# A change to a kernel

A Trainium2 kernel in Tile for eight cores. Each change is traced through the code before it is run; then its result is given, and at the end why.

## The inputs

From the reference program:

~~~python
D_MODEL = 1024
BATCH = 1
SEQ = 1024
DEPTH = 1
N_MIXERS = 2
EXPAND = 2
D_INNER = EXPAND * D_MODEL
SSD_HEAD_DIM = 64
SSD_HEADS = D_INNER // SSD_HEAD_DIM
SSD_GROUPS = 8
SSD_STATE = 128
SSD_CONV = 5
SSD_CHUNK = 128
CONV_DIM = D_INNER + 2 * SSD_GROUPS * SSD_STATE
SSD_IN = D_INNER + CONV_DIM + 2 * SSD_HEADS
POOL_WINDOWS = (2, 4, 8, 16)
POOL_GROUPS = len(POOL_WINDOWS)
POOL_GROUP_DIM = D_INNER // POOL_GROUPS
POOL_IN = 2 * D_INNER
EPS = 1e-6
DT_MIN = 1e-3
DT_MAX = 1e-1
kernel_name = "bidir_ssd_pool_hybrid"
_drawn_inputs = setup_float32
def setup_float32(seed: int = 0) -> dict:
    key = jax.random.key(0)
    ks = jax.random.split(key, 20)
    n_ssd = len(range(0, DEPTH, N_MIXERS))
    n_pool = DEPTH - n_ssd
    f32 = jnp.float32
    x = jax.random.normal(ks[0], (BATCH, SEQ, D_MODEL), f32)
    norm_w = 1.0 + 0.02 * jax.random.normal(ks[1], (DEPTH, D_MODEL), f32)
    ssd_w_in = jax.random.normal(ks[2], (n_ssd, D_MODEL, SSD_IN), f32) * D_MODEL ** -0.5
    ssd_conv_w = jax.random.normal(ks[3], (n_ssd, SSD_CONV, CONV_DIM), f32) * SSD_CONV ** -0.5
    ssd_conv_b = 0.02 * jax.random.normal(ks[4], (n_ssd, CONV_DIM), f32)
    dt0 = jnp.exp(jax.random.uniform(ks[5], (n_ssd, 2, SSD_HEADS), f32,
                                     math.log(DT_MIN), math.log(DT_MAX)))
    ssd_dt_bias = dt0 + jnp.log(-jnp.expm1(-dt0))
    ssd_a_log = jnp.log(jax.random.uniform(ks[6], (n_ssd, 2, SSD_HEADS), f32, 1.0, 16.0))
    ssd_d = 1.0 + 0.1 * jax.random.normal(ks[7], (n_ssd, SSD_HEADS), f32)
    ssd_norm_w = 1.0 + 0.02 * jax.random.normal(ks[8], (n_ssd, D_INNER), f32)
    ssd_w_out = jax.random.normal(ks[9], (n_ssd, D_INNER, D_MODEL), f32) * D_INNER ** -0.5
    pool_w_in = jax.random.normal(ks[10], (n_pool, D_MODEL, POOL_IN), f32) * D_MODEL ** -0.5
    pool_mix_w = jax.random.normal(ks[11], (n_pool, POOL_GROUPS, POOL_GROUP_DIM, POOL_GROUP_DIM),
                                   f32) * POOL_GROUP_DIM ** -0.5
    pool_scale = 1.0 + 0.1 * jax.random.normal(ks[12], (n_pool, D_INNER), f32)
    pool_w_out = jax.random.normal(ks[13], (n_pool, D_INNER, D_MODEL), f32) * D_INNER ** -0.5
    final_norm_w = 1.0 + 0.02 * jax.random.normal(ks[14], (D_MODEL,), f32)
    return {"x": x, "norm_w": norm_w,
            "ssd_w_in": ssd_w_in, "ssd_conv_w": ssd_conv_w, "ssd_conv_b": ssd_conv_b,
            "ssd_dt_bias": ssd_dt_bias, "ssd_a_log": ssd_a_log, "ssd_d": ssd_d,
            "ssd_norm_w": ssd_norm_w, "ssd_w_out": ssd_w_out,
            "pool_w_in": pool_w_in, "pool_mix_w": pool_mix_w, "pool_scale": pool_scale,
            "pool_w_out": pool_w_out, "final_norm_w": final_norm_w}
def setup_float32(seed=0):
    import zlib
    import numpy as np
    out = dict(_drawn_inputs(seed))
    spreads = {}
    factors = {}
    for name, (base, spread) in spreads.items():
        noise = np.random.default_rng([zlib.crc32(name.encode()), seed]).standard_normal(out[name].shape)
        drawn = base * np.exp(spread * noise) if base else spread * noise
        out[name] = __import__('jax').numpy.asarray(drawn.astype(out[name].dtype))
    for name, factor in factors.items():
        out[name] = (out[name] * factor).astype(out[name].dtype)
    return out
def setup_inputs():
    return {k: jnp.asarray(v).astype(jnp.bfloat16) for k, v in setup_float32(0).items()}
~~~

## The kernel

This version passes the check below.

~~~python
from concourse import mybir
import concourse.bass as bass
from concourse.kernels.custom_comms.operand import get_peer_info
from concourse.libnrt import PhysicalAddress, logical_to_physical_core_id
ALL = ("core_a", "core_b", "hbm")
BF = mybir.dt.bfloat16
F32 = mybir.dt.float32
AF = mybir.ActivationFunctionType
OP = mybir.AluOpType
EPS = 1e-6
GROUPS = [list(range(8))]
GATHERS = [(0, 1), (1, 2), (2, 3), (3, 4), (4, 5), (5, 6), (6, 7), (7, 8)]
def input_shard_spec():
    return {
        "ssd_w_out": (None, ALL, None),
        "ssd_norm_w": (None, ALL),
        "final_norm_w": (ALL,),
        "ssd_d": (None, ALL),
        "ssd_dt_bias": (None, None, ALL),
        "ssd_a_log": (None, None, ALL),
    }
def core_at(arm, rank):
    logical = arm.logical - arm.logical % 8 + rank
    return PhysicalAddress.from_phys(logical_to_physical_core_id(logical, arm.node_id_4), node_id=arm.node_id_4)
class Banks:
    def __init__(self, pool, banks):
        self.pool, self.banks, self.n = pool, banks, 0
    def tile(self, shape, dtype, name):
        b = self.banks[self.n % len(self.banks)]
        self.n += 1
        return self.pool.tile(shape, dtype, name=name, tag=f"bank{b}")
def kernel(tc, ins, outs):
    nc = tc.nc
    V, G, S, T, SP = nc.vector, nc.gpsimd, nc.scalar, nc.tensor, nc.sync
    x, win, wout = ins["x"], ins["ssd_w_in"], ins["ssd_w_out"]
    convw, convb = ins["ssd_conv_w"], ins["ssd_conv_b"]
    out = outs[0]
    LNEXP = "natural_log_exp_and_others"
    order = [3, 4, 2, 5, 1, 6, 0, 7]
    forder = [0, 7, 1, 6, 2, 5, 3, 4]
    ck = lambda c: slice(128 * c, 128 * c + 128)
    with (
        tc.sbuf_pool(name="const", bufs=1) as cp,
        tc.sbuf_pool(name="big", bufs=1) as bp,
        tc.sbuf_pool(name="work", bufs=3) as wp,
        tc.sbuf_pool(name="row", bufs=2) as qp,
        tc.psum_pool(name="ps", bufs=1) as ps_pool,
        tc.manual_schedule(),
    ):
        pA, pC = Banks(ps_pool, range(5)), Banks(ps_pool, range(5, 8))
        pO, pY, pP = Banks(ps_pool, [0]), Banks(ps_pool, [1, 2]), Banks(ps_pool, [3, 4])
        pL = Banks(ps_pool, [0, 1, 2])
        ident = cp.tile([128, 128], BF, name="ident")
        masks = cp.tile([128, 2, 128], BF, name="masks")
        smask = cp.tile([128, 2, 128], BF, name="smask")
        ones = cp.tile([128, 128], BF, name="ones")
        epst = cp.tile([128, 1], F32, name="epst")
        nrm = cp.tile([8, 128], BF, name="nrm")
        snrm = cp.tile([2, 128], BF, name="snrm")
        prm = cp.tile([6, 4, 128], BF, name="prm")
        dtb = cp.tile([128, 8], BF, name="dtb")
        alog = cp.tile([128, 8], BF, name="alog")
        drow = cp.tile([128, 4], BF, name="drow")
        xT = bp.tile([128, 8, 1024], BF, name="xT", tag="xT")
        xTn = bp.tile([128, 8, 1024], BF, name="xTn", tag="xTn")
        Wbc = bp.tile([128, 8, 2, 128], BF, name="Wbc", tag="Wbc")
        Wx = bp.tile([128, 8, 256], BF, name="Wx", tag="Wx")
        Wz = bp.tile([128, 8, 256], BF, name="Wz", tag="Wz")
        Wdt64 = bp.tile([128, 8, 2, 32], BF, name="Wdt64")
        Wdt = bp.tile([128, 8, 2, 4], BF, name="Wdt")
        xres = bp.tile([128, 8, 128], BF, name="xres")
        wo = bp.tile([128, 2, 1024], BF, name="wo")
        fnw = bp.tile([128, 128], BF, name="fnw")
        def xload(eng, k):
            eng.dma_start(out=xT[:, k, :], in_=x[0, :, ck(k)], transpose=True)
        V.memset(ones[:], 1.0)
        V.memset(epst[:], EPS)
        mhalf = cp.tile([128, 1], F32, name="mhalf")
        V.memset(mhalf[:], -0.5)
        def tri(dst, op, pat, mult):
            G.affine_select(out=dst, in_=ones[:], pattern=[[pat, 128]], compare_op=op, fill=0.0,
                            base=0, channel_multiplier=mult)
        wv_ = win[0].rearrange("(k p) c -> p k c", p=128)
        wbc_ = win[0, :, 4096:6144].rearrange("(k p) (b c) -> p k b c", p=128, b=2)
        S.preload_act_table_set(LNEXP)
        for k in range(8):
            xload(SP, k)
        G.dma_start(out=nrm[0:8, :], in_=ins["norm_w"][0].rearrange("(k p) -> k p", p=128))
        pid_g = G.partition_id()
        tri(ident[:], OP.is_equal, -1, 1)
        for k in range(0, 8, 2):
            G.dma_start(out=Wx[:, k:k + 2], in_=wv_[:, k:k + 2, bass.ds(pid_g * 256 + 2048, 256)])
        G.dma_start(out=prm[0:5, 0:2, :], in_=convw[0, :, 2048:4096].rearrange("k (b c) -> k b c", b=2)[:, :, bass.ds(pid_g * 128, 128)])
        G.dma_start(out=prm[0:5, 2:4, :], in_=convw[0, :, bass.ds(pid_g * 256, 256)].rearrange("k (t p) -> k t p", p=128))
        G.dma_start(out=prm[5:6, 0:2, :], in_=convb[:, 2048:4096].rearrange("k (b c) -> k b c", b=2)[:, :, bass.ds(pid_g * 128, 128)])
        G.dma_start(out=prm[5:6, 2:4, :], in_=convb[:, bass.ds(pid_g * 256, 256)].rearrange("k (t p) -> k t p", p=128))
        for q, (o, pt, mu) in enumerate(((OP.is_ge, 1, -1), (OP.is_ge, -1, 1))):
            tri(masks[:, q, :], o, pt, mu)
        for q, (o, pt, mu) in enumerate(((OP.is_gt, -1, 1), (OP.is_gt, 1, -1))):
            tri(smask[:, q, :], o, pt, mu)
        pid_s = SP.partition_id()
        SP.dma_start(out=dtb[:], in_=ins["ssd_dt_bias"][0].flatten().unsqueeze(0).to_broadcast([128, 8]))
        SP.dma_start(out=alog[:], in_=ins["ssd_a_log"][0].flatten().unsqueeze(0).to_broadcast([128, 8]))
        SP.dma_start(out=drow[:], in_=ins["ssd_d"][:].to_broadcast([128, 4]))
        SP.dma_start(out=snrm[:], in_=ins["ssd_norm_w"][0].rearrange("(k p) -> k p", p=128))
        SP.dma_start(out=fnw[:], in_=ins["final_norm_w"][:].unsqueeze(0).to_broadcast([128, 128]))
        SP.dma_start(out=wo[:], in_=wout[0].rearrange("(k p) e -> p k e", p=128))
        SP.dma_start(out=xres[:], in_=x[0, :, bass.ds(pid_s * 128, 128)].rearrange("(c p) e -> p c e", p=128))
        pre = [bp.tile([128, 1028], BF, name=f"pre{t}") for t in range(4)]
        for t in range(4):
            G.memset(pre[t][:, 0:2], 0.0)
            G.memset(pre[t][:, 1026:1028], 0.0)
        warm = pC.tile([128, 128], F32, name="warm")
        for _ in range(34):
            T.matmul(warm[:], ones[:], ones[:], start=True, stop=True)
        nps = pC.tile([128, 8], BF, name="nps")
        T.transpose(nps[:], nrm[:], ident[0:8, 0:8])
        ncol = cp.tile([128, 8], F32, name="ncol")
        V.tensor_copy(ncol[:], nps[:])
        gath = [bp.tile([128, 8, q1 - q0, 65], F32, name=f"gath{q0}") for q0, q1 in GATHERS]
        for g in gath[:4]:
            G.memset(g[:], 0.0)
        G.dma_start(out=Wdt64[:], in_=wv_[:, :, 6144:6208].rearrange("p k (d j) -> p k d j", d=2))
        for j in range(2):
            G.dma_start(out=Wbc[:, :, j], in_=wbc_[:, :, j, bass.ds(pid_g * 128, 128)])
        G.dma_start(out=Wz[:], in_=wv_[:, :, bass.ds(pid_g * 256, 256)])
        G.tensor_copy(Wdt[:], Wdt64[:, :, :, bass.ds(pid_g * 4, 4)])
        for g in gath[4:]:
            G.memset(g[:], 0.0)
        accX = {i: pA.tile([128, 512], F32, name=f"accX{i}") for i in (2, 3, 0, 1)}
        dtps = pC.tile([128, 8, 8], F32, name="dtps")
        ssp = pC.tile([128, 8], F32, name="ssp")
        pcol = cp.tile([128, 4, 6], F32, name="pcol")
        pcolb = cp.tile([128, 4, 6], BF, name="pcolb")
        dgw = bp.tile([128, 4, 5, 128], BF, name="dgw", tag="dgw")
        aneg = cp.tile([128, 8], F32, name="aneg")
        sqs = {}
        def dtmm(k):
            for c in range(8):
                T.matmul(dtps[:, c, :], xTn[:, k, ck(c)], Wdt[:, k].rearrange("p a b -> p (a b)"),
                         start=(k == 0 and c == 0), stop=(k == 7), skip_group_check=True)
        def ssmm(k):
            for c in range(8):
                T.matmul(ssp[:, c:c + 1], sqs[k][:, ck(c)], ones[:, 0:1],
                         start=(k == 0 and c == 0), stop=(k == 6), skip_group_check=True)
        for k in range(8):
            sqs[k] = qp.tile([128, 1024], BF, name="sq", tag="sq", bufs=6)
            S.activation(sqs[k][:], xT[:, k, :], AF.Square)
            V.tensor_scalar(xTn[:, k, :], xT[:, k, :], ncol[:, k:k + 1], None, OP.mult)
            if k % 2 == 0 and k >= 2:
                V.tensor_tensor(sqs[k - 2][:], sqs[k - 2][:], sqs[k - 1][:], OP.add)
            for t in range(2):
                for h in range(2):
                    T.matmul(accX[2 * t + h][:], Wx[:, k, 128 * t:128 * t + 128], xTn[:, k, 512 * h:512 * h + 512],
                             start=(k == 0), stop=(k == 7))
            if k % 2 and k >= 3:
                ssmm(k - 3)
        V.tensor_tensor(sqs[6][:], sqs[6][:], sqs[7][:], OP.add)
        for k in range(3):
            dtmm(k)
        ssmm(6)
        for k in range(3, 8):
            dtmm(k)
        rl = cp.tile([128, 8], F32, name="rl")
        rlb = cp.tile([128, 8], BF, name="rlb")
        S.activation(aneg[:], alog[:], AF.Exp)
        V.tensor_scalar(aneg[:], aneg[:], -1.0, None, OP.mult)
        S.activation(rl[:], ssp[:], AF.Ln, scale=1.0 / 1024, bias=epst[:])
        S.activation(rl[:], rl[:], AF.Exp, scale=-0.5)
        V.tensor_copy(rlb[:], rl[:])
        def evac_pre(t, h, ps):
            V.tensor_tensor(pre[t][:, 2 + 512 * h:2 + 512 * h + 512], ps[:], rbc[:, 512 * h:512 * h + 512], OP.mult)
        def bcproj(t, h):
            a = pA.tile([128, 512], F32, name="accbc")
            for k in range(8):
                T.matmul(a[:], Wbc[:, k, t, :], xTn[:, k, 512 * h:512 * h + 512],
                         start=(k == 0), stop=(k == 7))
            return a
        v = cp.tile([128, 8, 8], F32, name="v")
        av = cp.tile([128, 8, 8], F32, name="av")
        dt = cp.tile([128, 8, 8], F32, name="dt")
        dA = cp.tile([128, 8, 8], F32, name="dA")
        ahi = cp.tile([128, 8, 8], BF, name="ahi")
        alo = cp.tile([128, 8, 8], BF, name="alo")
        V.tensor_tensor(v[:], dtps[:], rl[:].unsqueeze(2).to_broadcast([128, 8, 8]), OP.mult)
        V.tensor_tensor(v[:], v[:], dtb[:].unsqueeze(1).to_broadcast([128, 8, 8]), OP.add)
        V.scalar_tensor_tensor(av[:], v[:], -1.0, v[:], OP.mult, OP.max)
        rbc = bp.tile([128, 1024], F32, name="rbc")
        for h in range(2):
            rps = pC.tile([128, 4, 128], F32, name="rps")
            for j in range(4):
                T.matmul(rps[:, j, :], rlb[:, 4 * h + j:4 * h + j + 1].to_broadcast([128, 128]), ident[:], start=True, stop=True)
            (S.copy if h == 0 else V.tensor_copy)(rbc[:, 512 * h:512 * h + 512], rps[:].rearrange("p a b -> p (a b)"))
        pps = pC.tile([128, 4, 6], BF, name="pps")
        for t in range(4):
            T.transpose(pps[:, t, :], prm[:, t, :], ident[0:6, 0:6])
        V.tensor_copy(pcol[:], pps[:])
        V.tensor_copy(pcolb[:], pps[:])
        S.activation(av[:], av[:], AF.Exp, scale=-1.0)
        S.activation(av[:], av[:], AF.Ln, bias=1.0)
        V.scalar_tensor_tensor(dt[:], v[:], 0.0, av[:], OP.max, OP.add)
        V.tensor_tensor(dA[:], dt[:], aneg[:].unsqueeze(1).to_broadcast([128, 8, 8]), OP.mult)
        V.tensor_copy(ahi[:], dA[:])
        V.tensor_tensor(alo[:], dA[:], ahi[:], OP.subtract)
        evac_pre(3, 0, accX[2])
        evac_pre(3, 1, accX[3])
        ax = {0: bcproj(0, 0)}
        scol = cp.tile([128, 2], F32, name="scol")
        res = {}
        Ps = {}
        def re_build(c, eng):
            r = bp.tile([128, 2, 4, 128], BF, name=f"RE{c}", tag=f"M{c}")
            eng.tensor_tensor(r[:], masks[:].unsqueeze(2).to_broadcast([128, 2, 4, 128]),
                              ahi[:, c, :].rearrange("p (d h) -> p d h", d=2).unsqueeze(3).to_broadcast([128, 2, 4, 128]),
                              OP.mult)
            res[c] = r
        eps = {}
        def decay_mm(c, pool=pC):
            r = res[c]
            ep = pool.tile([128, 512], F32, name="ep")
            T.matmul(ep[:], smask[:, 0, :], r[:, 0].rearrange("p h l -> p (h l)"), start=True, stop=False)
            T.matmul(ep[:], smask[:, 1, :], r[:, 1].rearrange("p h l -> p (h l)"), start=False, stop=True)
            eps[c] = ep
        def decay_exp(c):
            P = bp.tile([128, 4, 128], BF, name=f"P{c}")
            S.activation(P[:].rearrange("p h l -> p (h l)"), eps[c][:], AF.Exp)
            Ps[c] = P
        smp = pC.tile([128, 192], F32, name="smp")
        sme = cp.tile([128, 192], F32, name="sme")
        wv = cp.tile([128, 8, 4, 4], F32, name="wv")
        decx = bp.tile([128, 6, 8, 64], BF, name="decx")
        xs = {}
        def decays():
            for q, (lt, j0) in enumerate(((masks[:, 0, :], 0), (masks[:, 1, :], 4), (smask[:, 0, :], 0), (smask[:, 1, :], 4))):
                o = smp[:, 32 * q:32 * q + 32].rearrange("p (c h) -> p c h", h=4)
                T.matmul(o, lt, ahi[:, :, j0:j0 + 4], start=True, stop=False)
                T.matmul(o, lt, alo[:, :, j0:j0 + 4], start=False, stop=True)
            dco = smp[:, 128:192].rearrange("p (i j) -> p i j", j=8)
            T.matmul(dco[:, :, 0:4], ones[:], ahi[:, :, 0:4], start=True, stop=False)
            T.matmul(dco[:, :, 0:4], ones[:], alo[:, :, 0:4], start=False, stop=True)
            for i in range(8):
                T.matmul(dco[:, i, 4:8], ones[:], ahi[:, 7 - i, 4:8], start=True, stop=False)
                T.matmul(dco[:, i, 4:8], ones[:], alo[:, 7 - i, 4:8], start=False, stop=True)
            S.activation(sme[:], smp[:], AF.Exp)
        def xs_expand(c, copy):
            w_ = bp.tile([128, 4, 4, 64], BF, name=f"xs{c}")
            copy(w_[:], wv[:, c].unsqueeze(3).to_broadcast([128, 4, 4, 64]))
            xs[c] = w_
        def dec_expand(i):
            G.tensor_copy(decx[:, i - 1], sme[:, 128 + 8 * i:136 + 8 * i].unsqueeze(2).to_broadcast([128, 8, 64]))
        def dgwb(t):
            G.tensor_tensor(dgw[:, t], ident[:].unsqueeze(1).to_broadcast([128, 5, 128]),
                            pcolb[:, t, 0:5].unsqueeze(2).to_broadcast([128, 5, 128]), OP.mult)
        evac_pre(2, 0, accX[0])
        evac_pre(2, 1, accX[1])
        cva = [bp.tile([128, 1024], BF, name=f"cva{k}") for k in range(5)]
        def tap(k, eng):
            src, w = pre[3][:, k:k + 1024], pcol[:, 3, k:k + 1]
            if eng is S:
                S.activation(cva[k][:], src, AF.Copy, scale=w)
            else:
                V.tensor_scalar(cva[k][:], src, w, None, OP.mult)
        for t in (2, 0, 1):
            dgwb(t)
        decays()
        ax[1] = bcproj(0, 1)
        tap(1, S)
        tap(3, S)
        for k in (0, 2, 4):
            tap(k, V)
        G.tensor_copy(wv[:, :, 0:2, :], dt[:].rearrange("p c (d h) -> p c d h", d=2))
        G.tensor_tensor(wv[:, :, 2:4, :], dt[:].rearrange("p c (d h) -> p c d h", d=2),
                        sme[:, 64:128].rearrange("p (d c h) -> p c d h", d=2, h=4), OP.mult)
        V.tensor_tensor(cva[0][:], cva[0][:], cva[2][:], OP.add)
        V.tensor_tensor(cva[0][:], cva[0][:], cva[4][:], OP.add)
        evac_pre(0, 0, ax[0])
        evac_pre(0, 1, ax[1])
        for k in (1, 3):
            V.tensor_tensor(cva[0][:], cva[0][:], cva[k][:], OP.add)
        for i in range(4):
            xs_expand(forder[i], G.tensor_copy)
        for i in range(1, 7):
            dec_expand(i)
        for n in range(2, 5):
            re_build(order[n], G)
        for i in (6, 7):
            xs_expand(forder[i], G.tensor_copy)
        act = bp.tile([128, 4, 1024], BF, name="act")
        cpss = {}
        def conv(t, h):
            cps = pA.tile([128, 512], F32, name="cps")
            for k in range(5):
                T.matmul(cps[:], dgw[:, t, k, :], pre[t][:, 512 * h + k:512 * h + k + 512],
                         start=(k == 0), stop=(k == 4))
            cpss[t, h] = cps
        cvc = [bp.tile([128, 512], BF, name=f"cvc{k}") for k in range(5)]
        def conv_c1():
            for k in range(5):
                V.tensor_scalar(cvc[k][:], pre[1][:, 512 + k:1024 + k], pcol[:, 1, k:k + 1], None, OP.mult)
            for a, b in ((0, 1), (2, 3), (0, 2), (0, 4)):
                V.tensor_tensor(cvc[a][:], cvc[a][:], cvc[b][:], OP.add)
            cpss[1, 1] = cvc[0]
        def silu(t, h):
            S.activation(act[:, t, 512 * h:512 * h + 512], cpss[t, h][:], AF.Silu, bias=pcol[:, t, 5:6])
        BT, CT = act[:, 0, :], act[:, 1, :]
        Drow = drow[:].unsqueeze(2).to_broadcast([128, 4, 64])
        Bn = bp.tile([128, 8, 128], BF, name="Bn", tag="Wbc")
        cbs = bp.tile([128, 8, 128], BF, name="cbs")
        cbm = bp.tile([128, 8, 2, 128], BF, name="cbm")
        zt = bp.tile([128, 8, 256], BF, name="zt", tag="Wx")
        xd = bp.tile([128, 8, 4, 64], BF, name="xd")
        Hs = bp.tile([128, 8, 512], BF, name="Hs")
        Pm, zps, xns = {}, {}, {}
        def bnat(h):
            bps = pC.tile([128, 4, 128], BF, name="bps")
            for j in range(4):
                T.transpose(bps[:, j, :], BT[:, ck(4 * h + j)], ident[:])
            S.copy(Bn[:, 4 * h:4 * h + 4, :], bps[:])
        def cbmat(h):
            cb = pC.tile([128, 4, 128], F32, name="cb")
            for j in range(4):
                T.matmul(cb[:, j, :], BT[:, ck(4 * h + j)], CT[:, ck(4 * h + j)], start=True, stop=True)
            S.copy(cbs[:, 4 * h:4 * h + 4, :], cb[:])
        def cbmask(h):
            V.tensor_tensor(cbm[:, 4 * h:4 * h + 4], cbs[:, 4 * h:4 * h + 4, :].unsqueeze(2).to_broadcast([128, 4, 2, 128]),
                            masks[:].unsqueeze(1).to_broadcast([128, 4, 2, 128]), OP.mult)
        def mix(c):
            m = bp.tile([128, 2, 4, 128], BF, name=f"M{c}", tag=f"M{c}")
            V.tensor_tensor(m[:], Ps[c][:].unsqueeze(1).to_broadcast([128, 2, 4, 128]),
                            cbm[:, c].unsqueeze(2).to_broadcast([128, 2, 4, 128]), OP.mult)
            Pm[c] = m
        def zproj(n):
            zp = pA.tile([128, 256], F32, name="zp")
            for k in range(8):
                T.matmul(zp[:], xTn[:, k, ck(order[n])], Wz[:, k, :], start=(k == 0), stop=(k == 7))
            zps[n] = zp
        def zsilu(n):
            c = order[n]
            S.activation(zt[:, c, :], zps[n][:], AF.Silu, scale=rl[:, c:c + 1])
        def xscale(c):
            xps = pC.tile([128, 2, 128], BF, name="xps")
            for t in range(2):
                T.transpose(xps[:, t, :], act[:, 2 + t, ck(c)], ident[:])
            xn = bp.tile([128, 256], BF, name=f"xn{c}")
            S.copy(xn[:], xps[:].rearrange("p a b -> p (a b)"))
            V.tensor_tensor(
                xs[c][:], xn[:].rearrange("p (h q) -> p h q", h=4).unsqueeze(1).to_broadcast([128, 4, 4, 64]),
                xs[c][:], OP.mult)
            xns[c] = xn
        def dscale(c):
            G.tensor_tensor(xd[:, c], xns[c][:].rearrange("p (h q) -> p h q", h=4), Drow, OP.mult)
        def state(i, bank=pA):
            sp = bank.tile([128, 512], F32, name="sp")
            T.matmul(sp[:, 0:256], Bn[:, i, :], xs[i][:, 2].rearrange("p h q -> p (h q)"), start=True, stop=True)
            T.matmul(sp[:, 256:512], Bn[:, 7 - i, :], xs[7 - i][:, 3].rearrange("p h q -> p (h q)"), start=True, stop=True)
            if i == 0:
                S.copy(Hs[:, 1, :], sp[:])
            else:
                tmp = wp.tile([128, 512], BF, name="tmp", tag="tmp")
                V.tensor_tensor(tmp[:], Hs[:, i, :], decx[:, i - 1].rearrange("p a b -> p (a b)"), OP.mult)
                V.tensor_tensor(Hs[:, i + 1, :], tmp[:], sp[:], OP.add)
        conv(2, 0)
        silu(2, 0)
        conv(2, 1)
        silu(2, 1)
        re_build(order[0], V)
        re_build(order[1], V)
        ax[2] = bcproj(1, 0)
        sps = pC.tile([128, 2], BF, name="sps")
        T.transpose(sps[:], snrm[:], ident[0:2, 0:2])
        V.tensor_copy(scol[:], sps[:])
        for t in range(2):
            V.tensor_scalar(wo[:, t, :], wo[:, t, :], scol[:, t:t + 1], None, OP.mult)
        S.activation(act[:, 3, :], cva[0][:], AF.Silu, bias=pcol[:, 3, 5:6])
        xs_expand(forder[4], S.copy)
        conv(0, 0)
        xscale(0)
        xscale(7)
        silu(0, 0)
        evac_pre(1, 0, ax[2])
        conv(0, 1)
        silu(0, 1)
        xscale(1)
        xscale(6)
        xs_expand(forder[5], S.copy)
        ax[3] = bcproj(1, 1)
        bnat(0)
        bnat(1)
        evac_pre(1, 1, ax[3])
        conv_c1()
        zproj(0)
        zsilu(0)
        state(0)
        xscale(2)
        xscale(5)
        conv(1, 0)
        silu(1, 0)
        state(1)
        silu(1, 1)
        xscale(3)
        xscale(4)
        zproj(1)
        zsilu(1)
        state(2)
        cbmat(0)
        cbmat(1)
        zproj(2)
        zsilu(2)
        zproj(3)
        zsilu(3)
        state(3)
        for n in range(2):
            dscale(order[n])
        re_build(order[5], G)
        for n in range(2, 4):
            dscale(order[n])
        re_build(order[6], G)
        for n in range(4, 6):
            dscale(order[n])
        re_build(order[7], G)
        for n in range(6, 8):
            dscale(order[n])
        cbmask(0)
        cbmask(1)
        zproj(4)
        zsilu(4)
        zproj(5)
        zsilu(5)
        zproj(6)
        zsilu(6)
        zproj(7)
        zsilu(7)
        S.preload_act_table_set(LNEXP)
        state(4)
        state(5)
        yT = bp.tile([128, 8, 2, 128], BF, name="yT", tag="Wz")
        part = bp.tile([128, 8, 8, 128], BF, name="part", tag="xTn")
        recv = bp.tile([128, 8, 8, 128], BF, name="recv", tag="xT")
        hs = bp.tile([128, 8, 65], F32, name="hs")
        pieces = [(n, 1) for n in range(8)]
        st = {}
        def stA(n, bank=pO):
            c = order[n]
            yo = bank.tile([128, 2, 4, 64], F32, name="yo")
            lo, hi = (0 if c > 0 else 1), (2 if c < 7 else 1)
            if c > 0:
                T.matmul(yo[:, 0].rearrange("p h q -> p (h q)"), CT[:, ck(c)], Hs[:, c, 0:256], start=True, stop=True)
            if c < 7:
                T.matmul(yo[:, 1].rearrange("p h q -> p (h q)"), CT[:, ck(c)], Hs[:, 7 - c, 256:512], start=True, stop=True)
            tt = wp.tile([128, 2, 4, 64], BF, name="tt", tag="tt")
            ev = sme[:, 0:64].rearrange("p (d c h) -> p c d h", d=2, h=4)[:, c]
            V.tensor_tensor(tt[:, lo:hi], yo[:, lo:hi], ev[:, lo:hi].unsqueeze(3).to_broadcast([128, hi - lo, 4, 64]), OP.mult)
            adds = [tt[:, d] for d in range(lo, hi)]
            adds.append(xd[:, c])
            if 2 <= n < 7:
                u = wp.tile([128, 4, 64], BF, name="u", tag="u")
                G.tensor_tensor(u[:], adds[0], adds[1], OP.add)
                if len(adds) == 3:
                    G.tensor_tensor(u[:], u[:], adds[2], OP.add)
                adds = [u[:]]
            st[n] = adds
        def stM(n):
            c = order[n]
            yp = pY.tile([128, 256], F32, name="yp")
            for d in range(2):
                for h in range(4):
                    T.matmul(yp[:, 64 * h:64 * h + 64], Pm[c][:, d, h, :], xs[c][:, d, h, :],
                             start=(d == 0 and h == 0), stop=False, skip_group_check=True)
            st[n] = (st[n], yp)
        def stB(n):
            c = order[n]
            adds, yp = st[n]
            for a in adds[::-1]:
                T.matmul(yp[:], ident[:], a.rearrange("p h q -> p (h q)"), start=False, stop=(a is adds[0]), skip_group_check=True)
            yg = wp.tile([128, 256], BF, name="yg", tag="yg")
            V.tensor_tensor(yg[:], yp[:], zt[:, c, :], OP.mult)
            st[n] = yg
        def stS(n):
            yg = st[n]
            ysq = wp.tile([128, 256], BF, name="ysq", tag="ysq")
            ss = wp.tile([128, 1], F32, name="ss", tag="ss")
            S.activation(ysq[:], yg[:], AF.Square, accum_out=ss[:])
            G.tensor_scalar(ss[:], ss[:], 1.0 / 256, EPS, OP.mult, OP.add)
            G.tensor_tensor(ss[:], ss[:], mhalf[:], OP.pow)
            st[n] = (yg, ss)
        def stC(n):
            yg = st[n][0] if isinstance(st[n], tuple) else st[n]
            ytp = pC.tile([128, 2, 128], BF, name="ytp")
            for t in range(2):
                T.transpose(ytp[:, t, :], yg[:, 128 * t:128 * t + 128], ident[:])
            S.copy(yT[:, n], ytp[:])
        def stD(n, e, half=None):
            w, o = (4, 4 * e) if half is None else (2, 4 * e + 2 * half)
            pp = (pL if n == 7 else pP).tile([128, w, 128], F32, name="pp")
            for t in range(2):
                T.matmul(pp[:].rearrange("p r e -> p (r e)"), yT[:, n, t, :], wo[:, t, 128 * o:128 * (o + w)], start=(t == 0), stop=(t == 1))
            return pp
        def evac(n, e, pp):
            yg, ss = st[n]
            if isinstance(pp, list):
                V.tensor_scalar(part[:, n, 4 * e:4 * e + 2, :], pp[0][:], ss[:], None, OP.mult)
                S.activation(part[:, n, 4 * e + 2:4 * e + 4, :], pp[1][:], AF.Copy, scale=ss[:])
            elif (e == 0) != (n == 6) or n in (1, 3):
                S.activation(part[:, n, 4 * e:4 * e + 4, :], pp[:], AF.Copy, scale=ss[:])
            else:
                V.tensor_scalar(part[:, n, 4 * e:4 * e + 4, :], pp[:], ss[:], None, OP.mult)
        def hsum(q, defer=False):
            n0, m = pieces[q]
            hp = pC.tile([128, m, 128], F32, name="hp")
            for j in range(m):
                T.matmul(hp[:, j, :], ident[:], xres[:, order[n0 + j], :], start=(j == 0), stop=False, skip_group_check=True)
            for r in range(8):
                T.matmul(hp[:], ident[:], recv[:, n0:n0 + m, r, :], start=False, stop=(r == 7), skip_group_check=True)
            V.tensor_tensor(hs[:, n0, 0:64].bitcast(BF), hp[:, 0], fnw[:], OP.mult)
            st["hp", q] = hp
            if not defer:
                hsquare(q)
        def hsquare(q):
            hp = st["hp", q]
            hsq = wp.tile([128, 128], BF, name="hsq", tag="hsq")
            S.activation(hsq[:], hp[:, 0], AF.Square, accum_out=hs[:, q, 64:65])
        fss = {}
        def finA(i):
            q0, q1 = GATHERS[i]
            fs = wp.tile([128, q1 - q0], F32, name=f"fs{q0}", tag="fs")
            V.reduce_sum(fs[:], gath[i][:, :, :, 64:65].rearrange("p r q o -> p q (r o)"), axis=mybir.AxisListType.X)
            S.activation(fs[:], fs[:], AF.Abs_reciprocal_sqrt, scale=1.0 / 1024, bias=epst[:])
            for q in range(q0, q1):
                fss[q] = (gath[i][:, :, q - q0, 0:64].bitcast(BF), fs[:, q - q0:q - q0 + 1])
        def finB(q, parts=1):
            c = order[q]
            cols, scale = fss[q]
            ob = bp.tile([128, 8, 128], BF, name=f"ob{c}", tag=f"xs{c}")
            n = 8 // parts
            for i in range(0, 8, n):
                V.tensor_scalar(ob[:, i:i + n], cols[:, i:i + n], scale, None, OP.mult)
                SP.dma_start(out=out[0, ck(c), 128 * i:128 * (i + n)], in_=ob[:, i:i + n].rearrange("p r e -> p (r e)"))
        with tc.collective(replica_groups=GROUPS, shared_outs=[recv[:], *(g[:] for g in gath)], sems=17) as cc:
            def gp(n):
                dst = recv[:, n:n + 1]
                inc = cc.remote_dma_broadcast_einops(dst, part[:, n:n + 1], remote_sem=cc.sems[n], local_sem=cc.sems[16],
                                                     rearrange="R p j S e -> S p j R e")
                cc.wait_inc(cc.sems[n], inc, acquire=[dst])
            def engines(arm, src, dst):
                return get_peer_info(core_at(arm, src), core_at(arm, dst)).peer_dma_mask
            def gh(i):
                q0, q1 = GATHERS[i]
                sent, arrived = cc.sems[16], cc.sems[8 + i]
                for arm in tc.SwitchCoreId([mybir.EngineType.Pool]):
                    rank, dst = arm.logical % 8, core_at(arm, 0)
                    mask = engines(arm, rank, 0)
                    cc.remote_dma(gath[i][:, rank], hs[:, q0:q1, :], remote_sem=arrived, local_sem=sent,
                                  pid=dst.pnc, routing_id=dst.rid, dma_engine_mask=mask)
                    if rank == 0:
                        cc.wait_inc(arrived, sum(engines(arm, r, 0).bit_count() for r in range(8)), acquire=[gath[i][:]])
                    if i == len(GATHERS) - 1:
                        cc.wait_inc(sent, 8 * G.remote_dma_broadcast_local_sem_inc + len(GATHERS) * mask.bit_count(),
                                    acquire_for_writing=[hs[:], part[:]], block_collective=True)
            def decay(n, **kw):
                decay_mm(order[n], **kw)
                decay_exp(order[n])
            for n in range(3):
                decay(n)
            mix(order[0])
            mix(order[1])
            stA(0)
            decay(3, pool=pP)
            stA(1, pP)
            decay(4)
            stM(0)
            decay(5)
            mix(order[2])
            for m in range(7):
                if m > 0:
                    stA(m + 1)
                stM(m + 1)
                stB(m)
                if 0 < m < 6:
                    mix(order[m + 2])
                if m == 6:
                    finB(0)
                if m == 2:
                    state(6, pC)
                if m == 0:
                    decay_mm(order[6])
                if m >= 1:
                    evac(m - 1, 0, stD(m - 1, 0))
                if m < 6:
                    stS(m)
                if m >= 1:
                    pp = stD(m - 1, 1)
                stC(m)
                if m == 6:
                    stS(m)
                if m >= 5:
                    finA(m - 5)
                if m == 0:
                    decay_exp(order[6])
                if m == 1:
                    decay(7)
                    S.preload_act_table_set("abs_reciprocal_sqrt_and_small")
                if m >= 1:
                    evac(m - 1, 1, pp)
                if m >= 4:
                    gh(m - 4)
                if m >= 1:
                    gp(m - 1)
                if m >= 3:
                    hsum(m - 3)
            stB(7)
            finB(1)
            pp = stD(6, 0)
            stS(7)
            evac(6, 0, pp)
            pp = stD(6, 1)
            stC(7)
            evac(6, 1, pp)
            gh(3)
            gp(6)
            hsum(4)
            gh(4)
            evac(7, 0, stD(7, 0))
            evac(7, 1, [stD(7, 1, h) for h in range(2)])
            gp(7)
            finA(2)
            finB(2)
            hsum(5)
            gh(5)
            finA(3)
            finB(3)
            hsum(6)
            gh(6)
            finA(4)
            finB(4)
            hsum(7)
            gh(7)
            finA(5)
            finB(5)
            finA(6)
            finB(6)
            finA(7)
            finB(7, 2)
~~~

## The check

Each version is built for the chip and then run in the instruction-level simulator with its race detector on. The run must end, and the outputs must be finite and agree with the reference within bounds. A version can fail by a data race, a semaphore race, a deadlock, NaN or inf, wrong values, a read of memory that it has not written, or a refusal by the build. The simulator fills memory that was never written with NaN and refuses most reads of bytes that still belong to an earlier tile. Tile gives a tile its slot at its first write; tiles of one tag take their slots in the order in which the code first writes them, while other ready work may be reordered; a deadlock over slots is found when the kernel is built.

## Change 1, to the kernel above

~~~diff
--- before.py
+++ after.py
@@ -513,7 +513,10 @@
                 T.matmul(hp[:], ident[:], recv[:, n0:n0 + m, r, :], start=False, stop=(r == 7), skip_group_check=True)
             V.tensor_tensor(hs[:, n0, 0:64].bitcast(BF), hp[:, 0], fnw[:], OP.mult)
             st["hp", q] = hp
-            if not defer:
+            if defer:
+                sq = wp.tile([128, 128], F32, name="sq7")
+                V.tensor_tensor_reduce(sq[:], hp[:, 0], hp[:, 0], 1.0, 0.0, OP.mult, OP.add, hs[:, q, 64:65])
+            else:
                 hsquare(q)
         def hsquare(q):
             hp = st["hp", q]
@@ -590,6 +593,8 @@
                 if m >= 1:
                     pp = stD(m - 1, 1)
                 stC(m)
+                if m == 3:
+                    S.preload_act_table_set("abs_reciprocal_sqrt_and_small")
                 if m == 6:
                     stS(m)
                 if m >= 5:
@@ -598,7 +603,6 @@
                     decay_exp(order[6])
                 if m == 1:
                     decay(7)
-                    S.preload_act_table_set("abs_reciprocal_sqrt_and_small")
                 if m >= 1:
                     evac(m - 1, 1, pp)
                 if m >= 4:
@@ -617,22 +621,22 @@
             evac(6, 1, pp)
             gh(3)
             gp(6)
+            finA(2)
             hsum(4)
             gh(4)
             evac(7, 0, stD(7, 0))
             evac(7, 1, [stD(7, 1, h) for h in range(2)])
             gp(7)
-            finA(2)
+            finA(3)
             finB(2)
             hsum(5)
             gh(5)
-            finA(3)
             finB(3)
             hsum(6)
             gh(6)
             finA(4)
             finB(4)
-            hsum(7)
+            hsum(7, True)
             gh(7)
             finA(5)
             finB(5)
~~~

### Trace

1. Hunks in order.
 - `hsum`: with `defer` true, a new work tile `sq7` (F32 [128, 128]) and `V.tensor_tensor_reduce`, with `hp[:, 0]` twice and accumulator `hs[:, q, 64:65]`.
 - Loop: `S.preload_act_table_set("abs_reciprocal_sqrt_and_small")` leaves m == 1 and appears at m == 3 after `stC`.
 - Tail: `finA(2)` goes before `hsum(4)`, and `finA(3)` goes to directly after `gp(7)`, before `finB(2)`.
 - Tail: `hsum(7)` becomes `hsum(7, True)`.

2. Is an Exp left without its table? `decay_exp(order[6])` runs at m == 0 and `decay(7)` at m == 1, both before the moved load. The first `finA` is at m == 5, after m == 3. Square and Copy lie between. The table order holds.

3. Does an early `finA` wait for something sent later? `finA(2)` reads `gath[2]`. `gh(2)` is written at m == 6, fed by `hsum(2)` at m == 5. `finA(3)` reads `gath[3]`. `gh(3)` precedes `gp(6)`, fed by `hsum(3)` at m == 6. Both sends are issued on every core before these reads, and rank 0 holds them by `cc.wait_inc(arrived, ..., acquire=[gath[i][:]])`. No cycle arises here.

4. Slots of tag `fs`: three. `fs0`, `fs1`, `fs2` fill them. `fs3` reuses the slot of `fs0`, whose reader `finB(0)` stands at m == 6. `fs4` takes the slot of `fs1`, read by `finB(1)` after `stB(7)`. `fs5` takes that of `fs2`, read by `finB(2)` earlier. No reader stands behind a reuse.

5. Who writes `hs[:, 7, 64:65]` before `gh(7)` now? Only the new instruction, since `hsquare(7)` is skipped. Its destination is the same fp32 column, and `gh(7)` is traced after it.

6. Are its operands legal? `hp` comes from `pC.tile([128, m, 128], F32, name="hp")`, which is PSUM, and `hp[:, 0]` is both tensor inputs. The Trainium skill's PSUM page says a VectorE instruction may take at most one tensor input from PSUM, and the second is read as zeros without an error. The listed exceptions do not cover this instruction. If built, the sum of squares for piece 7 would be zero, so `finA(7)` would scale its rows by about `1/sqrt(EPS)` = 1000. A builder check could refuse it first; that check is not printed.

7. Does `sq7` fit? With `bufs=3` and its own name as tag, it needs 3 × 512 = 1536 bytes. The total is close, so it is added up with 32-byte padding.
 - big, first part: xT and xTn 32768; Wbc, Wx, Wz 12288; Wdt64 and Wdt 1152; xres 2048; wo 4096; fnw 256; pre 4 × 2080 = 8320; gath 8 × 2080 = 16640; dgw 5120; rbc 4096. Sum 86784.
 - big, second part: M tags 16384; P 8192; xs 16384; decx 6144; cva 10240; act 8192; cvc 5120; cbs 2048; cbm 4096; xd 4096; Hs 8192; xn 4096; hs 2080. Sum 95264, so big is 182048. Bn, zt, yT, part, recv and ob reuse tags.
 - row: `sq`, six of 2048, 12288.
 - work before: (tmp 1024, tt 1024, u 512, yg 512, ysq 512, ss 32, hsq 256, fs 32) × 3 = 11712.
 - const: masks, ident, ones and smask 1536; nrm, snrm and prm 1536; v, av, dt, dA, ahi, alo 1280; sme 768; wv 512; small columns 480. Sum 6112.
 Before: 212160. The SBUF page gives about 208 KiB usable, leaving about 700. After: 213696, which is about 900 over.

8. PSUM for `hp`: bank assignment in `pC` is unchanged, as the number of `tile` calls is unchanged. The deferred path has one Vector reader following another, both after the matmul with `stop=(r == 7)`.

9. Weighing: the pools are all open together and the tags are permanent, so the excess is met when space is assigned, before any run. The doubled PSUM input is a second, independent fault, either refused at build or giving wrong values for piece 7. The moved `finA` calls and table load close. The forecast is a refusal by the build, with wrong values as the fallback if both building steps let it through.

Verdict before the run: the build refuses it (chance of passing: 4 in 100).

### Result

The version was refused by the build.

~~~text
AssertionError: custom_op TENSOR_TENSOR_REDUCE: in0 and in1 are both PSUM; copy one to SBUF first
~~~

## Trying a fix

Step 6 found it: `in0` and `in1` of TENSOR_TENSOR_REDUCE are both `hp[:, 0]`, in PSUM. One operand must come through SBUF. Step 7's count, about 900 bytes over, would be met later, so the copy and `sq7` borrow existing `work` tags. No other Vector line pairs PSUM inputs.

~~~diff
--- before.py
+++ after.py
@@ -515,6 +515,8 @@
             st["hp", q] = hp
             if defer:
-                sq = wp.tile([128, 128], F32, name="sq7")
-                V.tensor_tensor_reduce(sq[:], hp[:, 0], hp[:, 0], 1.0, 0.0, OP.mult, OP.add, hs[:, q, 64:65])
+                hc = wp.tile([128, 128], F32, name="hc7", tag="tt")
+                V.tensor_copy(hc[:], hp[:, 0])
+                sq = wp.tile([128, 128], F32, name="sq7", tag="u")
+                V.tensor_tensor_reduce(sq[:], hc[:], hp[:, 0], 1.0, 0.0, OP.mult, OP.add, hs[:, q, 64:65])
             else:
                 hsquare(q)
~~~

Only `hp[:, 0]` remains in PSUM, and the fp32 copy keeps its values. Both new tiles need 512 bytes, within the 1024 of `tt` and the 512 of `u`, so step 7's total stays at 212160. Earlier tiles of those tags have their last readers by `stB(7)`, ahead of `hsum(7, True)`, so no slot cycle arises. The remaining risk is the reduce itself, whose argument order and accumulator behaviour appear nowhere else in the kernel. Chance of passing: 80 in 100.

The patched version passed the check.

The run confirms that one SBUF operand suffices and that `V.tensor_tensor_reduce` gives values within bounds here; the patched version was not run on a chip. The patch cures the fault and keeps every part of the change, at the price of one Vector copy and two borrowed slots. "Step 7's count, about 900 bytes over, would be met later" was never tested. `bufs=1` on `sq7` was another place to save space.

## Why change 1 failed

The deciding rule is in the Trainium skill's PSUM page: a VectorE instruction may take at most one tensor input from PSUM. The rule counts inputs, so naming one view twice gives no exemption. Before the change, piece 7 went through `hsquare(7)`, whose ScalarE Square has a single tensor input. The neighbouring `V.tensor_tensor` into `hs` is accepted because its second input, `fnw`, is in SBUF.

On a chip. The build refuses this version, so no program exists and nothing reaches a chip.

The trace in hindsight. The outcome was right, but a cause that no run showed was ranked first: step 9 says "the excess is met when space is assigned, before any run", whereas no space refusal was reported.

Step 6 holds the real cause. It left open whether a builder check exists; the message settles that it does.

Step 7's sums recount correctly (212160 before, 213696 with `sq7` under its own tag), but its limit rests on "about 208 KiB". The patched version puts `sq7` and the copy under existing tags and needs no added space, so its pass does not show whether 213696 would fit. It keeps the moved `finA` calls, which supports steps 3 and 4 for this check. It also keeps the deferred reduce, which supports step 5: that instruction alone fills the sum for piece 7.

To carry over. When an operation on PSUM data moves to a two-input VectorE instruction, such as a sum of squares that a ScalarE activation computed before, check the memory of each tensor input: passing one PSUM view twice already makes two PSUM inputs. Rank such a plain operand violation above a space total whose limit is only approximate.
